# A change to a kernel

A Trainium2 kernel in raw Bass. Each change is traced through the code before it is run; then its result is given, and at the end why.

## The inputs

From the reference program:

~~~python
D_MODEL = 1024
BATCH = 1
SEQ = 512
DEPTH = 1
CHUNK = 64
N_META = 16
LN_EPS = 1e-5
RMS_EPS = 1e-6
HG_HEADS = 8
HG_DK = 128
HG_DV = D_MODEL // HG_HEADS
HG_K_WIDTH = HG_HEADS * HG_DK
HG_V_WIDTH = HG_HEADS * HG_DV
LRU_WIDTH = D_MODEL
LRU_BLOCKS = 8
LRU_BLOCK = LRU_WIDTH // LRU_BLOCKS
CONV_W = 4
LRU_C = 8.0
SPLIT_SIZES = (HG_K_WIDTH, HG_K_WIDTH, HG_V_WIDTH, HG_V_WIDTH, LRU_WIDTH, LRU_WIDTH, D_MODEL, D_MODEL)
IN_COLS = 2 * HG_K_WIDTH + 2 * HG_V_WIDTH + 2 * LRU_WIDTH + 2 * D_MODEL
N_EXPERTS = 64
TOP_K = 6
D_EXPERT = 256
D_SHARED = 256
ROUTED_SCALE = 2.5
EXPERT_BLOCK = 128
DEEPNORM_ALPHA = (2.0 * DEPTH) ** 0.25
DEEPNORM_BETA = (8.0 * DEPTH) ** -0.25
kernel_name = 'hybrid_hgrn2_rglru_moe_block'
~~~

The reference program's inputs, by name, type and shape:

~~~text
x: float32 [1, 512, 1024]
meta_tokens: float32 [16, 1024]
ln_in_g: float32 [1024]
ln_in_b: float32 [1024]
w_in: float32 [1, 1024, 8192]
b_in: float32 [1, 8192]
hg_lb_logits: float32 [2, 1024]
hg_norm_g: float32 [1, 128]
conv_w: float32 [1, 4, 1024]
conv_b: float32 [1, 1024]
lru_wa: float32 [1, 8, 128, 128]
lru_ba: float32 [1, 1024]
lru_wx: float32 [1, 8, 128, 128]
lru_bx: float32 [1, 1024]
lru_lambda: float32 [1, 1024]
w_out: float32 [1, 1024, 1024]
ln1_g: float32 [1, 1024]
ln1_b: float32 [1, 1024]
router_w: float32 [1, 1024, 64]
router_bias: float32 [1, 64]
we_gate: float32 [1, 64, 1024, 256]
we_up: float32 [1, 64, 1024, 256]
we_down: float32 [1, 64, 256, 1024]
ws_gate: float32 [1, 1024, 256]
ws_up: float32 [1, 1024, 256]
ws_down: float32 [1, 256, 1024]
ln2_g: float32 [1, 1024]
ln2_b: float32 [1, 1024]
~~~

## The kernel

This version passes the check below. Parts that the changes do not touch are left out, as marked.

~~~python
from contextlib import ExitStack
import numpy as np
import concourse.bass as bass
from concourse import mybir
P = 128
D = 1024
KB = D // P
META = 16
T = 512
TA = META + T
TT = T // P
HEADS = 8
GROUPS = 8
GQ, GF, GV, GO, GX, GL, GHG, GLRU = range(8)
PAIRS = GROUPS // 2
PARTS = 4
W_ORDER = (GF, GV, GQ, GX, GO, GL, GHG, GLRU)
EARLY = 2
CHUNK = 64
SUB = 16
NSUB = CHUNK // SUB
NCH = T // CHUNK
CONV_W = 4
E = 64
TOP_K = 6
F = 256
SLOTS = 64
EXTRA = T * TOP_K // SLOTS
ITEMS = E + EXTRA
QUAD = 4
QUADS_MAX = ITEMS // QUAD
CHUNK_W = 2048
CHUNKS = 3
RAW = 6
FAR = 4096.0
ALPHA = 2.0 ** 0.25
LN_EPS, RMS_EPS = 1e-5, 1e-6
ROUTED_SCALE = 2.5
GELU_A, GELU_B = 0.044715, 2.0 * 0.7978845608028654
(C_BQ, C_BF, C_BV, C_BG, C_BX, C_BL, C_BHG, C_BLRU, C_NG, C_W0, C_W1, C_W2, C_W3, C_CB, C_BA,
 C_BI) = range(16)
NCOL = 16
ALU = mybir.AluOpType
ACT = mybir.ActivationFunctionType
# ... lines 45 to 48 left out
AX = mybir.AxisListType.X
class Steps:
    def __init__(self, eng, sem, base=0):
        self.eng, self.sem, self.base, self.n = eng, sem, base, 0
    def __call__(self, ins):
        self.n += 1
        ins.then_inc(self.sem, 1)
        self.eng.wait_ge(self.sem, self.base + self.n)
    def add(self, ins):
        self.n += 1
        ins.then_inc(self.sem, 1)
    def sync(self):
        self.eng.wait_ge(self.sem, self.base + self.n)
def program(nc, a, out, stop=9, dbg=None):
    with ExitStack() as whole:
        sems = {}
        def sem(name):
            if name not in sems:
                sems[name] = whole.enter_context(nc.semaphore(name))
            return sems[name]
        top = [(nc.sbuf_base + 63) // 64 * 64]
        def sb(name, shape, dt=F32, at=None):
            size = int(np.prod(shape[1:])) * (2 if dt == BF16 else 4)
            if at is None:
                at = top[0]
                top[0] += (size + 63) // 64 * 64
                assert top[0] <= nc.sbuf_usable_end, (name, top[0])
            return nc.alloc_sbuf_tensor_at(name, shape, dt, offset=at)
        pair = [whole.enter_context(nc.psum_tensor(f"pair{i}", [P, 1024], F32)) for i in range(4)]
# ... lines 78 to 110 left out
def project_out(pe, mem, banks, t, n, j):
    return pe.matmul(banks[2 * (t % 2) + n][:, :], mem["merged"][:, j, t * P:(t + 1) * P],
                     mem["w_raw"][:, j // 2, j % 2, n * 512:(n + 1) * 512], start=(j == 0), stop=(j == HEADS - 1))
def front(nc, a, sem, sb, banks, mem, stop, dbg, top, raw_at, persist, phase, after_w):
    ident, ones, acc, merged, w_raw = (mem[n] for n in ("ident", "ones", "acc", "merged", "w_raw"))
    low, low_end = [raw_at], raw_at + (RAW - 2) * CHUNK_W * 4
    def sb_low(name, shape):
        at = low[0]
        low[0] += int(np.prod(shape[1:])) * 4
        assert low[0] <= low_end
        return sb(name, shape, at=at)
# ... lines 122 to 126 left out
    cols = sb("cols", [P, 2, KB])
    cmask = sb("cmask", [P, CHUNK])
    assert top[0] <= phase
    top[0] = after_w
# ... lines 131 to 134 left out
    def load_params(sp, j, s):
        sp.dma_start(par[s][:], a["head_cols"][j]).then_inc(sem(f"par_here_{s}"), 16)
        sp.dma_start(lw[s][:], a["lru_w"][j]).then_inc(sem(f"lw_here_{s}"), 16)
    def load_pair(sp, j, m):
        sp.dma_start(w_raw[:, m], a["w_in"][j, :, m]).then_inc(sem(f"w_here_{m}"), 16)
    def split_hi(act, j, n):
        act.wait_ge(sem(f"w_here_{n // 2}"), 16 * j + 16)
        act.activation(w[:, n % PARTS, 0], w_raw[:, n // 2, n % 2], ACT.Copy).then_inc(sem("w_hi_ready"), 1)
    def split_lo(pool, j, n):
        pool.wait_ge(sem("w_hi_ready"), GROUPS * j + n + 1)
        pool.tensor_tensor(w[:, n % PARTS, 1], w_raw[:, n // 2, n % 2], w[:, n % PARTS, 0].bitcast(F32),
                           ALU.subtract).then_inc(sem("w_lo_ready"), 1)
    def residual(eng, st, t):
        st(eng.tensor_tensor(acc[:, t], acc[:, t], g_row[:], ALU.mult))
        st(eng.tensor_tensor(acc[:, t], acc[:, t], b_row[:], ALU.add))
    both = top[0]
# ... lines 151 to 171 left out
            for m in range(1, PAIRS):
                load_pair(sp, 0, m)
            sp.dma_start(g_row[:], a["norm_rows"][0:1].broadcast_to([P, D])).then_inc(rows_here, 16)
            sp.dma_start(b_row[:], a["norm_rows"][1:2].broadcast_to([P, D])).then_inc(rows_here, 16)
        @block.vector
        def _(v):
            st = Steps(v, sem("dve_step"))
            st.add(v.memset(ones[:], 1.0))
            for t in range(TT + 1):
                n = P if t < TT else META
                v.wait_ge(x_here[t], 16)
                st.add(v.bn_stats(stats[0:n, t, 0], xin[0:n, t, 0:512]))
                st(v.bn_stats(stats[0:n, t, 1], xin[0:n, t, 512:1024]))
                st(v.bn_aggr(mv[0:n, t], stats[0:n, t]))
                v.tensor_scalar(rs[0:n, t, 0:1], mv[0:n, t, 1:2], LN_EPS, None, ALU.add).then_inc(var_ready, 1)
            for t in range(TT + 1):
                n = P if t < TT else META
                v.wait_ge(std_ready, t + 1)
                st(v.reciprocal(rs[0:n, t, 0:1], rs[0:n, t, 1:2]))
                v.tensor_scalar(acc[:, t] if t < TT else xin[0:n, t], xin[0:n, t], mv[0:n, t, 0:1], rs[0:n, t, 0:1],
                                ALU.subtract, ALU.mult).then_inc(xn_ready, 1)
            v.wait_ge(consts, 64)
            for k in range(KB):
                v.wait_ge(sem("h_ready"), k + 1)
                st(v.tensor_copy(hT[0][:, k], h[k % 4][:]))
                v.tensor_tensor(hT[1][:, k], h[k % 4][:], hT[0][:, k].bitcast(F32), ALU.subtract)\
                 .then_inc(sem("h_split"), 1)
            v.wait_ge(tr_ready, KB + 1)
            for k in range(KB):
                v.tensor_scalar(hTm[:, k], banks[4][:, k * META:(k + 1) * META], cols[:, 0, k:k + 1],
                                cols[:, 1, k:k + 1], ALU.mult, ALU.add)
        @block.scalar
        def _(act):
            for t in range(TT + 1):
                n = P if t < TT else META
                act.wait_ge(var_ready, t + 1)
                act.activation(rs[0:n, t, 1:2], rs[0:n, t, 0:1], ACT.Sqrt).then_inc(std_ready, 1)
            act.wait_ge(consts, 64)
            for k in range(KB):
                act.wait_ge(tr_ready, k + 1)
                if k >= 4:
                    act.wait_ge(sem("h_split"), k - 3)
                act.activation(h[k % 4][:], banks[k % 4][:, 0:T], ACT.Identity, scale=cols[:, 0, k:k + 1],
                               bias=cols[:, 1, k:k + 1]).then_inc(sem("h_ready"), 1)
                if k % 2:
                    split_hi(act, 0, k // 2)
        @block.tensor
        def _(pe):
            pe.wait_ge(consts, 64)
            pe.wait_ge(xn_ready, TT + 1)
            for k in range(KB):
                if k >= 4:
                    pe.wait_ge(sem("h_ready"), k - 3)
                for t in range(TT):
                    last = pe.transpose(banks[k % 4][:, t * P:(t + 1) * P], acc[:, t, k::KB], ident[:])
                last.then_inc(tr_ready, 1)
            for k in range(KB):
                last = pe.transpose(banks[4][:, k * META:(k + 1) * META], xin[0:META, TT, k::KB],
                                    ident[0:META, 0:META])
            last.then_inc(tr_ready, 1)
        @block.gpsimd
        def _(pool):
            for n in range(PARTS):
                split_lo(pool, 0, n)
    if stop <= 1:
        dump(nc, sem, dbg, acc[:, :, :])
        return
    top[0] = both
    low[0] = raw_at
    with nc.Block() as block:
        all_cols = sb("all_cols", [P, 3, HEADS])
        lam = sb("lam", [P, 6, HEADS])
        derived = sb("derived", [P, HEADS, 4])
        own = [sb(f"own{s}", [P, 4]) for s in range(2)]
        sig_f = sb_low("sig_f", [P, TA])
        f = sb_low("f", [P, TA])
        kk = sb_low("kk", [P, TA])
        b = sb_low("b", [P, TA])
        q = sb_low("q", [P, T])
        eq = sb_low("eq", [P, T])
        eb = sb_low("eb", [P, T])
        q_in = sb_low("q_in", [P, T])
        q_st = sb_low("q_st", [P, T])
        k_in = sb_low("k_in", [P, NSUB, NCH, CHUNK])
        k_st = sb("k_st", [P, TA])
        kT = sb("kT", [P, TT, P])
        kTm = sb("kTm", [META, P])
        vt = sb("vt", [P, TT, P])
        vm = sb("vm", [META, P])
        sc = sb("sc", [P, TT, CHUNK])
        S = sb_low("S", [P, NCH, P])
        o2 = sb("o2", [P, T])
        vT = o2
        vTm = sb("vTm", [P, META])
        rms = sb("rms", [P, T])
        y = sb("y", [P, T])
        xr = sb("xr", [P, CONV_W - 1 + TA])
        xc = sb("xc", [P, TA])
        rr = sb("rr", [P, TA])
        ii = sb("ii", [P, TA])
        la = sb("la", [P, TA])
        pp = sb("pp", [P, TA])
        u = sb("u", [P, TA])
        gx = sb("gx", [P, T])
        gt = sb("gt", [P, T])
        sg = [sb(f"sg{i}", [P, T]) for i in range(3)]
        eps = sb("eps", [P, 1])
        BF_, BQ_, BV_, BX_ = banks[0], banks[1], banks[2], banks[3]
        B4, B7 = banks[6], banks[7]
        B5, B6 = banks[4], banks[5]
        halves = lambda t: t[:, :].rearrange("p (t h s) -> p t h s", t=TT, h=2)
        of_half = lambda bank: bank[:, 0:TT * CHUNK].rearrange("p (t s) -> p t s", t=TT)
        chunked = lambda t: t.rearrange("p (c s) -> p c s", c=NCH)
        per_head = ("f_done q_done v_done vt_done x_done o_done l_done hg_done lru_done kt_done ri_done sc_done "
                    "kv_done out_done rms_done").split()
        pe_sem = {n: sem("pe_" + n) for n in per_head}
        @block.sync
        def _(sp):
            sp.dma_start(all_cols[:], a["all_cols"]).then_inc(sem("all_cols_here"), 16)
            def load_head(j, s, params=True):
                for m in range(PAIRS):
                    if m < 2:
                        sp.wait_ge(sem("w_lo_ready"), GROUPS * (j - 1) + 6 + 2 * m)
                        sp.wait_ge(sem("all_cols_here"), 16)
                    load_pair(sp, j, m)
                    if m == 0 and params:
                        load_params(sp, j, s)
            load_head(1, 1)
            with sp.Fori(1, HEADS // 2) as r:
                for s in range(2):
                    load_head(2 * r + s, s)
            load_head(HEADS, 0, False)
        @block.tensor
        def _(pe):
            for name in ("o_taken", "ri_taken", "l_taken", "hg_taken", "lru_taken"):
                pe.sem_inc(sem(name), 1)
            with pe.Fori(0, HEADS // 2) as r:
                for s in range(2):
                    j = 2 * r + s
                    def project(bank, g, meta_at=None, after=None):
                        n = W_ORDER.index(g)
                        pe.wait_ge(sem("w_lo_ready"), GROUPS * j + n + 1)
                        for k in range(KB):
                            for m, (pw, ph) in enumerate(((0, 0), (0, 1), (1, 0))):
                                last = pe.matmul(bank[:, 0:T], w[:, n % PARTS, pw, k * P:(k + 1) * P], hT[ph][:, k],
                                                 start=(k == 0 and m == 0), stop=(k == KB - 1 and m == 2))
                        if meta_at is not None:
                            if after:
                                pe.wait_ge(sem(after), j + 1)
                            for k in range(KB):
                                last = pe.matmul(B7[:, meta_at:meta_at + META], w_raw[:, n // 2, n % 2, k * P:(k + 1) * P],
                                                 hTm[:, k], start=(k == 0), stop=(k == KB - 1))
                        return last
                    pe.wait_ge(sem("o_taken"), j + 1)
                    pe.wait_ge(sem("ri_taken"), j + 1)
                    project(BF_, GF, 0).then_inc(pe_sem["f_done"], 1)
                    pe.wait_ge(sem("hg_taken"), j + 1)
                    project(BV_, GV, 64, "f_taken").then_inc(pe_sem["v_done"], 1)
                    pe.wait_ge(sem("l_taken"), j + 1)
                    project(BQ_, GQ).then_inc(pe_sem["q_done"], 1)
                    pe.wait_ge(sem("v_taken"), j + 1)
                    for t in range(TT):
                        pe.transpose(BV_[:, t * P:(t + 1) * P], vT[:, t * P:(t + 1) * P], ident[:])
                    pe.transpose(B7[0:META, 128:256], vTm[:], ident[:]).then_inc(pe_sem["vt_done"], 1)
                    pe.wait_ge(sem("lru_taken"), j + 1)
                    project(BX_, GX, 16, "vt_taken").then_inc(pe_sem["x_done"], 1)
                    pe.wait_ge(sem("f_taken"), j + 1)
                    project(BF_, GO).then_inc(pe_sem["o_done"], 1)
                    pe.wait_ge(sem("qk_ready"), j + 1)
                    for t in range(TT):
                        pe.transpose(B4[:, t * P:(t + 1) * P], k_st[:, META + t * P:META + (t + 1) * P], ident[:])
                    pe.wait_ge(sem("x_taken"), j + 1)
                    pe.transpose(B7[0:META, 256:384], k_st[:, 0:META], ident[:]).then_inc(pe_sem["kt_done"], 1)
                    pe.wait_ge(sem("q_taken"), j + 1)
                    project(BQ_, GL).then_inc(pe_sem["l_done"], 1)
                    pe.wait_ge(sem("xc_ready"), j + 1)
                    pe.wait_ge(sem(f"lw_here_{s}"), 16 * r + 16)
                    pe.wait_ge(sem("kt_taken"), j + 1)
                    for i, bank in enumerate((B5, B6)):
                        pe.matmul(bank[:, 0:T], lw[s][:, i], xc[:, META:TA], start=True, stop=True)
                        last = pe.matmul(B7[:, 32 + 16 * i:48 + 16 * i], lw[s][:, i], xc[:, 0:META],
                                         start=True, stop=True)
                    last.then_inc(pe_sem["ri_done"], 1)
                    pe.wait_ge(sem("kt_taken"), j + 1)
                    for c in range(NCH):
                        t, h0 = c // 2, CHUNK * (c % 2)
                        for i in range(NSUB):
                            last = pe.matmul(B4[h0:h0 + CHUNK, t * CHUNK + i * SUB:t * CHUNK + (i + 1) * SUB],
                                             k_in[:, i, c], q_in[:, c * CHUNK + i * SUB:c * CHUNK + (i + 1) * SUB],
                                             start=True, stop=True)
                    last.then_inc(pe_sem["sc_done"], 1)
                    pe.wait_ge(sem("ri_taken"), j + 2)
                    pe.matmul(B7[:, 384:512], kTm[:], vm[:], start=True, stop=True)
                    for c in range(NCH - 1):
                        t, h0 = c // 2, CHUNK * (c % 2)
                        last = pe.matmul((B5, B6)[c % 2][:, t * P:(t + 1) * P], kT[h0:h0 + CHUNK, t],
                                         vt[h0:h0 + CHUNK, t], start=True, stop=True)
                    last.then_inc(pe_sem["kv_done"], 1)
                    pe.wait_ge(sem("vt_taken"), j + 1)
                    project(BV_, GHG).then_inc(pe_sem["hg_done"], 1)
                    pe.wait_ge(sem("sc_ready"), j + 1)
                    pe.wait_ge(sem("S_ready"), j + 1)
                    for c in range(NCH):
                        t, h0 = c // 2, CHUNK * (c % 2)
                        o = (B4, B6)[c % 2][:, t * CHUNK:(t + 1) * CHUNK]
                        pe.matmul(o, vt[h0:h0 + CHUNK, t], sc[h0:h0 + CHUNK, t], start=True, stop=False)
                        last = pe.matmul(o, S[:, c], q_st[:, c * CHUNK:(c + 1) * CHUNK], start=False, stop=True)
                    last.then_inc(pe_sem["out_done"], 1)
                    pe.wait_ge(sem("x_taken"), j + 1)
                    project(BX_, GLRU).then_inc(pe_sem["lru_done"], 1)
                    pe.wait_ge(sem("o2_ready"), j + 1)
                    pe.matmul(B5[:, 0:T], ones[:], o2[:], start=True, stop=True).then_inc(pe_sem["rms_done"], 1)
            for name in ("o_taken", "l_taken", "hg_taken", "lru_taken"):
                pe.wait_ge(sem(name), HEADS + 1)
            for j in range(HEADS):
                if j % 2 == 0:
                    pe.wait_ge(sem(f"w_here_{j // 2}"), 16 * (HEADS + 1))
                if j == HEADS - 1:
                    pe.wait_ge(sem("merged_done"), HEADS)
                for t in range(EARLY):
                    for n in range(2):
                        last = project_out(pe, mem, banks, t, n, j)
            last.then_inc(sem("mix_done"), EARLY)
        @block.scalar
        def _(act):
            act.wait_ge(sem("eps_ready"), 1)
            act.wait_ge(sem("lam_ready"), 1)
            act.activation(lam[:, 1], lam[:, 0], ACT.Exp)
            act.activation(derived[:, :, 0], derived[:, :, 1], ACT.Sigmoid).then_inc(sem("elam_ready"), 1)
            with act.Fori(0, HEADS // 2) as r:
                for s in range(2):
                    j = 2 * r + s
                    c = lambda n: par[s][:, n:n + 1]
                    act.wait_ge(sem(f"par_here_{s}"), 16 * r + 16)
                    act.wait_ge(pe_sem["f_done"], j + 1)
                    act.activation(sig_f[:, 0:META], B7[:, 0:META], ACT.Sigmoid, bias=c(C_BF))
                    act.activation(sig_f[:, META:TA], BF_[:, 0:T], ACT.Sigmoid, bias=c(C_BF)).then_inc(sem("f_taken"), 1)
                    split_hi(act, j, 4)
                    act.wait_ge(sem("f_ready"), j + 1)
                    act.activation(u[:], f[:], ACT.Ln).then_inc(sem("lf_ready"), 1)
                    act.wait_ge(pe_sem["v_done"], j + 1)
                    act.activation(vTm[:], B7[:, 64:64 + META], ACT.Identity, bias=c(C_BV))
                    act.activation(vT[:], BV_[:, 0:T], ACT.Identity, bias=c(C_BV)).then_inc(sem("v_taken"), 1)
                    split_hi(act, j, 5)
                    act.wait_ge(pe_sem["q_done"], j + 1)
                    act.activation(eq[:], BQ_[:, 0:T], ACT.Sigmoid, bias=c(C_BQ)).then_inc(sem("sigq_ready"), 1)
                    split_hi(act, j, 6)
                    act.wait_ge(pe_sem["vt_done"], j + 1)
                    act.activation(vm[:], B7[0:META, 128:256], ACT.Copy)
                    act.activation(vt[:].rearrange("p t c -> p (t c)"), BV_[:, 0:T], ACT.Copy).then_inc(sem("vt_taken"), 1)
                    act.wait_ge(sem("args_ready"), j + 1)
                    act.activation(eq[:], eq[:], ACT.Exp)
                    act.activation(eb[:], b[:, META:TA], ACT.Exp)
                    for i in range(NSUB):
                        n = SUB * (i + 1)
                        act.activation(k_in[:, i, :, 0:n], k_in[:, i, :, 0:n], ACT.Exp)
                    act.activation(k_st[:], k_st[:], ACT.Exp).then_inc(sem("exps_ready"), 1)
                    act.wait_ge(pe_sem["x_done"], j + 1)
                    act.activation(xr[:, 3:3 + META], B7[:, 16:16 + META], ACT.Identity, bias=c(C_BX))
                    act.activation(xr[:, 3 + META:3 + TA], BX_[:, 0:T], ACT.Identity, bias=c(C_BX)).then_inc(sem("x_taken"), 1)
                    split_hi(act, j, 7)
                    act.wait_ge(pe_sem["o_done"], j + 1)
                    act.activation(sg[0][:], BF_[:, 0:T], ACT.Sigmoid, bias=c(C_BG)).then_inc(sem("sigo_ready"), 1)
                    split_hi(act, j + 1, 0)
                    act.wait_ge(pe_sem["kt_done"], j + 1)
                    act.activation(kTm[:], B7[0:META, 256:384], ACT.Copy)
                    act.activation(kT[:].rearrange("p t c -> p (t c)"), B4[:, 0:T], ACT.Copy).then_inc(sem("kt_taken"), 1)
                    act.wait_ge(pe_sem["l_done"], j + 1)
                    act.activation(gx[:], BQ_[:, 0:T], ACT.Identity, bias=c(C_BL)).then_inc(sem("l_taken"), 1)
                    split_hi(act, j + 1, 1)
                    act.wait_ge(pe_sem["ri_done"], j + 1)
                    act.activation(rr[:, 0:META], B7[:, 32:48], ACT.Sigmoid, bias=c(C_BA))
                    act.activation(rr[:, META:TA], B5[:, 0:T], ACT.Sigmoid, bias=c(C_BA))
                    act.activation(ii[:, 0:META], B7[:, 48:64], ACT.Sigmoid, bias=c(C_BI))
                    act.activation(ii[:, META:TA], B6[:, 0:T], ACT.Sigmoid, bias=c(C_BI)).then_inc(sem("ri_taken"), 1)
                    act.wait_ge(sem("ri_taken"), j + 2)
                    act.wait_ge(sem("gelu_arg"), j + 1)
                    act.activation(gt[:], gt[:], ACT.Sigmoid, scale=GELU_B).then_inc(sem("gelu_sig"), 1)
                    act.activation(la[:], rr[:], ACT.Exp, scale=own[s][:, 2:3])
                    act.activation(pp[:], rr[:], ACT.Tanh, scale=own[s][:, 3:4]).then_inc(sem("a_ready"), 1)
                    act.wait_ge(pe_sem["hg_done"], j + 1)
                    act.activation(sg[1][:], BV_[:, 0:T], ACT.Sigmoid, bias=c(C_BHG)).then_inc(sem("hg_taken"), 1)
                    split_hi(act, j + 1, 2)
                    act.wait_ge(pe_sem["out_done"], j + 1)
                    act.activation(halves(o2)[:, :, 0], of_half(B4), ACT.Square)
                    act.activation(halves(o2)[:, :, 1], of_half(B6), ACT.Square).then_inc(sem("o2_ready"), 1)
                    act.wait_ge(pe_sem["lru_done"], j + 1)
                    act.activation(sg[2][:], BX_[:, 0:T], ACT.Sigmoid, bias=c(C_BLRU)).then_inc(sem("lru_taken"), 1)
                    split_hi(act, j + 1, 3)
                    act.wait_ge(sem("u2_ready"), j + 1)
                    act.activation(pp[:], pp[:], ACT.Sqrt, scale=2.0).then_inc(sem("u_root"), 1)
                    act.wait_ge(pe_sem["rms_done"], j + 1)
                    act.activation(rms[:], B5[:, 0:T], ACT.Sqrt, bias=eps[:], scale=1.0 / P).then_inc(sem("rms_ready"), 1)
        @block.vector
        def _(v):
            N = 42
            st0 = Steps(v, sem("dve2_step"))
            st0.add(v.memset(k_in[:], 0.0))
            st0.add(v.memset(xr[:, 0:3], 0.0))
            v.memset(eps[:], RMS_EPS).then_inc(sem("eps_ready"), 1)
            v.wait_ge(sem("all_cols_here"), 16)
            st0(v.tensor_scalar(lam[:, 5], all_cols[:, 0], -1.0, None, ALU.mult))
            st0.add(v.tensor_scalar(lam[:, 2], lam[:, 5], 0.0, None, ALU.max))
            st0.add(v.tensor_tensor(derived[:, :, 1], all_cols[:, 1], all_cols[:, 2], ALU.subtract))
            st0(v.tensor_tensor(lam[:, 0], lam[:, 5], all_cols[:, 0], ALU.min))
            v.sem_inc(sem("lam_ready"), 1)
            v.wait_ge(sem("elam_ready"), 1)
            e_, t_, s2, ac = lam[:, 1], lam[:, 3], lam[:, 4], lam[:, 5]
            st0.add(v.tensor_scalar(derived[:, :, 1], derived[:, :, 0], -1.0, 1.0, ALU.mult, ALU.add))
            st0(v.tensor_scalar(t_, e_, 2.0, None, ALU.add))
            st0(v.reciprocal(t_, t_))
            st0(v.tensor_tensor(t_, t_, e_, ALU.mult))
            st0(v.tensor_tensor(s2, t_, t_, ALU.mult))
            st0(v.tensor_scalar(ac, s2, 2.0 / 15, 2.0 / 13, ALU.mult, ALU.add))
            for n in (11, 9, 7, 5, 3, 1):
                st0(v.tensor_tensor(ac, ac, s2, ALU.mult))
                st0(v.tensor_scalar(ac, ac, 2.0 / n, None, ALU.add))
            st0(v.tensor_tensor(ac, ac, t_, ALU.mult))
            st0(v.tensor_tensor(ac, ac, lam[:, 2], ALU.add))
            st0.add(v.tensor_scalar(derived[:, :, 2], ac, -8.0, None, ALU.mult))
            st0(v.tensor_scalar(derived[:, :, 3], ac, 8.0, None, ALU.mult))
            v.wait_ge(sem("rows_here"), 32)
            for t in range(TT // 2):
                residual(v, st0, t)
            with v.Fori(0, HEADS // 2) as r:
                for s in range(2):
                    j = 2 * r + s
                    st = Steps(v, sem("dve2_step"), N * j + st0.n)
                    c = lambda n: par[s][:, n:n + 1]
                    v.wait_ge(sem(f"par_here_{s}"), 16 * r + 16)
                    st(v.tensor_copy(own[s][:], derived[:, bass.ds(j, 1)].rearrange("p a n -> p (a n)")))
                    v.wait_ge(sem("f_taken"), j + 1)
                    st(v.tensor_scalar(f[:], sig_f[:], own[s][:, 1:2], own[s][:, 0:1], ALU.mult, ALU.add))
                    v.tensor_scalar(kk[:], f[:], -1.0, 1.0, ALU.mult, ALU.add).then_inc(sem("f_ready"), 1)
                    v.wait_ge(sem("lf_ready"), j + 1)
                    st(v.tensor_tensor_scan(b[:], reset[:], u[:], 0.0, ALU.mult, ALU.add))
                    b4 = b[:, META:TA].rearrange("p (c i s) -> p c i s", c=NCH, i=NSUB)
                    mid = b4[:, :, :, SUB // 2 - 1:SUB // 2]
                    bc = chunked(b[:, META:TA])
                    for i in range(NSUB):
                        n = SUB * (i + 1)
                        st.add(v.tensor_tensor(k_in[:, i, :, 0:n], mid[:, :, i].broadcast_to([P, NCH, n]),
                                               bc[:, :, 0:n], ALU.subtract))
                    st.add(v.tensor_tensor(chunked(k_st[:, META:TA]), bc[:, :, CHUNK - 1:CHUNK].broadcast_to([P, NCH, CHUNK]),
                                           bc, ALU.subtract))
                    st.add(v.tensor_tensor(k_st[:, 0:META], b[:, META - 1:META].broadcast_to([P, META]), b[:, 0:META],
                                           ALU.subtract))
                    v.wait_ge(sem("sigq_ready"), j + 1)
                    v.scalar_tensor_tensor(q[:], BQ_[:, 0:T], c(C_BQ), eq[:], ALU.add, ALU.mult).then_inc(sem("q_taken"), 1)
                    v.wait_ge(sem("q_taken"), j + 1)
                    st.add(v.tensor_tensor(eq[:].rearrange("p (c i s) -> p (c i) s", c=NCH, i=NSUB),
                                           b4.rearrange("p c i s -> p (c i) s"),
                                           mid.rearrange("p c i s -> p (c i) s").broadcast_to([P, NCH * NSUB, SUB]),
                                           ALU.subtract))
                    st.sync()
                    v.sem_inc(sem("args_ready"), 1)
                    v.wait_ge(sem("exps_ready"), j + 1)
                    st.add(v.tensor_tensor(q_in[:], q[:], eq[:], ALU.mult))
                    st.add(v.tensor_tensor(q_st[:], q[:], eb[:], ALU.mult))
                    kc = chunked(kk[:, META:TA])
                    for i in range(NSUB):
                        n = SUB * (i + 1)
                        st.add(v.tensor_tensor(k_in[:, i, :, 0:n], k_in[:, i, :, 0:n], kc[:, :, 0:n], ALU.mult))
                    st(v.tensor_tensor(k_st[:], k_st[:], kk[:], ALU.mult))
                    v.sem_inc(sem("qk_ready"), 1)
                    v.wait_ge(sem("x_taken"), j + 1)
                    st(v.tensor_scalar(xc[:], xr[:, 3:3 + TA], c(C_W3), c(C_CB), ALU.mult, ALU.add))
                    for i in range(3):
                        ins = v.scalar_tensor_tensor(xc[:], xr[:, i:i + TA], c(C_W0 + i), xc[:], ALU.mult, ALU.add)
                        if i < 2:
                            st(ins)
                        else:
                            ins.then_inc(sem("xc_ready"), 1)
                    v.wait_ge(sem("sigo_ready"), j + 1)
                    v.scalar_tensor_tensor(sg[0][:], BF_[:, 0:T], c(C_BG), sg[0][:], ALU.add, ALU.mult).then_inc(sem("o_taken"), 1)
                    v.wait_ge(sem("l_taken"), j + 2)
                    st(v.tensor_tensor(gt[:], gx[:], gx[:], ALU.mult))
                    st(v.tensor_scalar(gt[:], gt[:], GELU_A, 1.0, ALU.mult, ALU.add))
                    v.tensor_tensor(gt[:], gt[:], gx[:], ALU.mult).then_inc(sem("gelu_arg"), 1)
                    v.wait_ge(pe_sem["sc_done"], j + 1)
                    v.tensor_tensor(sc[:], B4[:, 0:TT * CHUNK].rearrange("p (t c) -> p t c", t=TT),
                                    cmask[:].rearrange("p (a c) -> p a c", a=1).broadcast_to([P, TT, CHUNK]),
                                    ALU.mult).then_inc(sem("sc_ready"), 1)
                    v.wait_ge(pe_sem["kv_done"], j + 1)
                    st(v.tensor_copy(S[:, 0], B7[:, 384:512]))
                    for n in range(1, NCH):
                        ins = v.scalar_tensor_tensor(S[:, n], S[:, n - 1], eb[:, n * CHUNK - 1:n * CHUNK],
                                                     (B5, B6)[(n - 1) % 2][:, (n - 1) // 2 * P:((n - 1) // 2 + 1) * P], ALU.mult, ALU.add)
                        if n < NCH - 1:
                            st(ins)
                        else:
                            ins.then_inc(sem("S_ready"), 1)
                    v.wait_ge(sem("ri_taken"), j + 2)
                    v.wait_ge(sem("a_ready"), j + 1)
                    st.add(v.tensor_tensor(ii[:], ii[:], xc[:], ALU.mult))
                    st(v.tensor_scalar(u[:], pp[:], 1.0, None, ALU.add))
                    st(v.reciprocal(u[:], u[:]))
                    v.tensor_tensor(pp[:], pp[:], u[:], ALU.mult).then_inc(sem("u2_ready"), 1)
                    v.wait_ge(sem("gelu_sig"), j + 1)
                    st(v.tensor_tensor(gx[:], gx[:], gt[:], ALU.mult))
                    v.wait_ge(sem("u_root"), j + 1)
                    st(v.tensor_tensor(u[:], pp[:], ii[:], ALU.mult))
                    st(v.tensor_tensor_scan(pp[:], la[:], u[:], 0.0, ALU.mult, ALU.add))
                    st(v.tensor_tensor(gx[:], gx[:], pp[:, META:TA], ALU.mult))
                    v.wait_ge(sem("lru_taken"), j + 2)
                    st(v.tensor_tensor(gx[:], gx[:], sg[2][:], ALU.mult))
                    v.wait_ge(sem("rms_ready"), j + 1)
                    st(v.reciprocal(y[:], rms[:]))
                    for h, bank in enumerate((B4, B6)):
                        st(v.scalar_tensor_tensor(halves(y)[:, :, h], of_half(bank), c(C_NG), halves(y)[:, :, h],
                                                  ALU.mult, ALU.mult))
# ... lines 583 to 591 left out
        def _(pool):
            gst = Steps(pool, sem("pool_step"))
            pool.wait_ge(sem("rows_here"), 32)
            for t in range(TT // 2, TT):
                residual(pool, gst, t)
            pool.sem_inc(sem("residual_done"), 1)
            with pool.Fori(0, HEADS) as j:
                for n in range(PARTS, GROUPS):
                    split_lo(pool, j, n)
                for n in range(PARTS):
                    split_lo(pool, j + 1, n)
    if stop <= 2:
        dump(nc, sem, dbg, merged[:, :, :])
def load_chunk(sp, a, raw, sem, slot, expert, c):
    src = a["w_gate_up"][expert, :, c] if c < 2 else a["w_down"][expert]
    return sp.dma_start(raw[:, slot], src).then_inc(sem(f"raw_here_{slot}"), 16)
def out_and_route(nc, a, sem, sb, banks, pair, mem, stop, dbg):
# ... lines 609 to 621 left out
    before = sb("before", [P, P])
# ... lines 623 to 628 left out
    with nc.Block() as block:
        @block.sync
        def _(sp):
            sp.dma_start(g1[:], a["norm_rows"][2:3].broadcast_to([P, D])).then_inc(sem("ln1_here"), 16)
            sp.dma_start(b1[:], a["norm_rows"][3:4].broadcast_to([P, D])).then_inc(sem("ln1_here"), 16)
            for t, n in ((rw, "router_w"), (rbias, "router_bias"), (before, "before"), (before2, "before2"),
                         (steps64, "steps64"), (steps4, "steps4"), (e_col, "e_col"), (iota, "iota"),
                         (onehot, "onehot")):
                src = a[n].broadcast_to([P, E]) if n == "router_bias" else a[n]
                sp.dma_start(t[:], src).then_inc(sem("route_here"), 16)
            sp.dma_start(ws_gu[:], a["ws_gate_up"]).then_inc(sem("shared_here"), 16)
            sp.dma_start(ws_dn[:], a["ws_down"]).then_inc(sem("shared_here"), 16)
            for n in range(RAW - 2):
                load_chunk(sp, a, raw, sem, n, n // CHUNKS, n % CHUNKS)
# ... lines 643 to 660 left out
            def normed(t):
                v.wait_ge(sem("std1_ready"), t + 1)
                st(v.reciprocal(rs[:, t, 0:1], rs[:, t, 1:2]))
                st(v.tensor_scalar(acc[:, t], acc[:, t], mv[:, t, 0:1], rs[:, t, 0:1], ALU.subtract, ALU.mult))
                st(v.tensor_tensor(acc[:, t], acc[:, t], g1[:], ALU.mult))
                v.tensor_tensor(acc[:, t], acc[:, t], b1[:], ALU.add).then_inc(sem("h1_ready"), 1)
            def mixed(t):
                v.wait_ge(sem("mix_done"), t + 1)
                v.scalar_tensor_tensor(acc[:, t], acc[:, t], ALPHA, pair[t % 2][:, :], ALU.mult, ALU.add)\
                 .then_inc(sem("mix_taken"), 1)
                v.wait_ge(sem("mix_taken"), t + 1)
                st.add(v.bn_stats(stats[:, t, 0], acc[:, t, 0:512]))
                st(v.bn_stats(stats[:, t, 1], acc[:, t, 512:1024]))
                st(v.bn_aggr(mv[:, t], stats[:, t]))
                v.tensor_scalar(rs[:, t, 0:1], mv[:, t, 1:2], LN_EPS, None, ALU.add).then_inc(sem("var1_ready"), 1)
# ... lines 676 to 683 left out
        def _(pool):
            for t in range(TT):
                pool.wait_ge(sem("x_hi_ready"), t + 1)
                pool.tensor_tensor(x_lo[:, t], acc[:, t].rearrange("p (q k) -> p k q", k=KB), x_hi[:, t].bitcast(F32),
                                   ALU.subtract)
        @block.scalar
        def _(act):
            def root(t):
                act.wait_ge(sem("var1_ready"), t + 1)
                act.activation(rs[:, t, 1:2], rs[:, t, 0:1], ACT.Sqrt).then_inc(sem("std1_ready"), 1)
            for t in range(EARLY):
                root(t)
            for t in range(TT):
# ... lines 697 to 702 left out
                act.activation(h1T[:, :, t * P:(t + 1) * P], pair[2 + t % 2][:, :].rearrange("p (k c) -> p k c", k=KB),
                               ACT.Copy).then_inc(sem("h1T_taken"), 1)
    sc = sb("scores", [P, TT, E])
    bs = sb("biased", [P, TT, E])
    top8 = sb("top8", [P, TT, 8])
# ... lines 708 to 723 left out
    with nc.Block() as block:
        R, PO, W_, SM = banks[0], banks[1], banks[6], banks[7]
        @block.sync
        def _(sp):
            for n in range(RAW - 2, RAW):
                load_chunk(sp, a, raw, sem, n, n // CHUNKS, n % CHUNKS)
        @block.tensor
        def _(pe):
# ... lines 732 to 744 left out
            for t in range(TT):
                for u in range(t):
                    pe.matmul(PO[:, t * E:(t + 1) * E], ones[:], chosen[:, u, 0], start=(u == 0), stop=False)
                last = pe.matmul(PO[:, t * E:(t + 1) * E], before[:], chosen[:, t, 0], start=(t == 0), stop=True)
            last.then_inc(sem("place_done"), 1)
            for t in range(TT):
# ... lines 751 to 754 left out
            for t in range(TT):
                if t == 1:
                    pe.wait_ge(sem("further_ready"), 1)
                    pe.matmul(SM[:, 1:2], before2[:], cnt[:, 1:2], start=True, stop=True).then_inc(sem("start_done"), 1)
                if t == 2:
                    pe.wait_ge(sem("pw_ready"), 1)
# ... lines 761 to 772 left out
            for t in range(TT):
                o = R[:, t * ITEMS:(t + 1) * ITEMS]
                pe.matmul(o, pwT[0:E, t], onehot[0:E], start=True, stop=False)
                pe.matmul(o, ones[0:E], base[0:E], start=False, stop=True)
            for t in range(TT):
                pe.matmul(W_[:, t * ITEMS:(t + 1) * ITEMS], pwT[E:P, t], onehot[E:P], start=True, stop=True)
            pe.matmul(SM[0:1, 0:ITEMS], e_col[0:E], onehot[0:E], start=True, stop=True)
            pe.matmul(SM[0:1, ITEMS:ITEMS + 1], ones[0:E, 0:1], cnt[0:E, 1:2], start=True, stop=True)\
              .then_inc(sem("tables_done"), 1)
        @block.scalar
        def _(act):
            act.wait_ge(sem("logits_done"), 1)
            act.activation(sc[:].rearrange("p t e -> p (t e)"), R[:, 0:TT * E], ACT.Sigmoid).then_inc(sem("scores_ready"), 1)
            for j in range(2):
                act.wait_ge(sem("shared_up_done"), j + 1)
                act.activation(aT[:, j], banks[2 + j][:, :], ACT.Silu).then_inc(sem("silu_ready"), 1)
            act.wait_ge(sem("pwT_done"), 1)
            act.activation(pwT[:].rearrange("p t c -> p (t c)"), PO[:, :], ACT.Copy).then_inc(sem("pwT_ready"), 1)
        @block.vector
        def _(v):
# ... lines 793 to 795 left out
            v.wait_ge(sem("scores_ready"), 1)
            st(v.tensor_tensor(bs[:], sc[:], each(rbias[:].rearrange("p (a e) -> p a e", a=1)), ALU.add))
            for t in range(TT):
                st.add(v.max(top8[:, t], bs[:, t]))
# ... lines 800 to 811 left out
            v.tensor_copy(chosen[:, :, 1], chosen[:, :, 0]).then_inc(sem("chosen_ready"), 1)
            st(v.tensor_tensor(sc[:], sc[:], chosen[:, :, 0], ALU.mult))
            st(v.tensor_reduce(norm[:, :, 0], sc[:], AX, ALU.add))
            st(v.reciprocal(norm[:, :, 1], norm[:, :, 0]))
            st(v.tensor_scalar(norm[:, :, 1], norm[:, :, 1], ROUTED_SCALE, None, ALU.mult))
            st(v.tensor_tensor(pw[:, :, E:2 * E], sc[:], each(norm[:, :, 1:2]), ALU.mult))
            v.wait_ge(sem("place_done"), 1)
            v.scalar_tensor_tensor(pw[:, :, 0:E], PO[:, 0:TT * E].rearrange("p (t e) -> p t e", t=TT), FAR,
# ... lines 820 to 858 left out
def experts(nc, a, sem, sb, banks, pair, mem, stop, dbg):
# ... lines 860 to 870 left out
    ST = [sb(f"ST{n}", [P, TT, P], F32R) for n in range(QUAD)]
# ... lines 872 to 875 left out
    GU, TR, WC, Y = banks[0], banks[1], banks[6], (pair[2], pair[3])
    TURN = banks[2:4]
    SUM = banks[4:8]
    XG = (banks[6], banks[7], banks[2], banks[3])
    LD = 1216
    flat = lambda x: x.rearrange("p a s -> p (a s)")
    def quads(eng):
        return eng.value_load(mem["quads"][0:1, 0:1], min_val=E // QUAD, max_val=QUADS_MAX)
    with nc.Block() as block:
# ... lines 885 to 887 left out
            def load(i, u, expert):
                for c in range(CHUNKS):
                    sp.wait_ge(sem(f"hi{c}_ready"), i - 1)
                    sp.wait_ge(sem(f"lo{c}_dve"), i - 1)
                    sp.wait_ge(sem(f"lo{c}_pool"), i - 1)
                    sp.wait_ge(sem("two_here"), 16)
                    load_chunk(sp, a, raw, sem, (CHUNKS * u + c) % RAW, expert, c)
# ... lines 895 to 905 left out
        def _(pe):
            def split_here(i, c):
                for name in (f"hi{c}_ready", f"lo{c}_dve", f"lo{c}_pool"):
                    pe.wait_ge(sem(name), i + 1)
            def gather(r):
                pe.wait_ge(sem("S_half"), r + 1)
                for k in range(KB):
                    if k >= 4:
                        pe.wait_ge(sem("xg_act" if k % 2 == 0 else "xg_dve"), 4 * r + k // 2 - 1)
                    for part in range(2):
                        for t in range(TT):
                            last = pe.matmul(XG[k % 4][:, part * 256:(part + 1) * 256], x_parts[part][:, t, k],
                                             Sr[:, t].rearrange("p u s -> p (u s)"), start=(t == 0), stop=(t == TT - 1))
                    last.then_inc(sem("x_done"), 1)
            def gate_up(i, u):
                for c in range(2):
                    split_here(i, c)
                    for k in range(KB // 2):
                        for part in range(2):
                            last = pe.matmul(GU[:, :], flat(xg[:, u, (KB // 2) * c + k]),
                                             split[c][:, part, k * 2 * F:(k + 1) * 2 * F],
                                             start=(c == 0 and k == 0 and part == 0),
                                             stop=(c == 1 and k == KB // 2 - 1 and part == 1))
                    last.then_inc(sem("gate_up_half"), 1)
            def turn(i):
                pe.wait_ge(sem("gu_ready"), i + 1)
                for m in range(4):
                    last = pe.matmul(TR[:, m * SLOTS:(m + 1) * SLOTS], gu[:, m * P:(m + 1) * P], two[:],
                                     start=True, stop=True)
                last.then_inc(sem("tr_done"), 1)
            def down(i, u):
                pe.wait_ge(sem("a_in_ready"), i + 1)
                split_here(i, 2)
                if u >= 2:
                    pe.wait_ge(sem("y_ready"), i)
                for n in range(2):
                    for j in range(2):
                        for part in range(2):
                            last = pe.matmul(Y[u % 2][:, n * 512:(n + 1) * 512], flat(a_in[:, j]),
                                             split[2][:, part, j * D + n * 512:j * D + (n + 1) * 512],
                                             start=(j == 0 and part == 0), stop=(j == 1 and part == 1))
                last.then_inc(sem("y_done"), 1)
            def scatter(q, g0, g1):
                for g in range(g0, g1):
                    t, n = g // 2, g % 2
                    pe.wait_ge(sem("sum_free"), 2 * TT * q + g + 1)
                    for u in range(QUAD):
                        last = pe.matmul(SUM[g % 4][:, :], ST[u][:, t], y[u][:, n * 512:(n + 1) * 512],
                                         start=(u == 0), stop=(u == QUAD - 1))
                    last.then_inc(sem("sum_done"), 1)
            def slots_turned(q):
                pe.wait_ge(sem("S_built"), q + 1)
                pe.wait_ge(sem("sum_free"), 2 * TT * q + 2 * TT + 4)
                for u in range(QUAD):
                    for t in range(TT):
                        at = (u % 2) * 512 + t * P
                        pe.transpose(TURN[u // 2].bitcast(BF16)[:, at:at + P], flat(Sb[:, t, u]), ident_b[:])
                        last = pe.matmul(WC[:, (u * TT + t) * 3:(u * TT + t) * 3 + 3], flat(Sb[:, t, u]),
                                         weight_of[:, bass.ds(QUAD * q + u, 1), t], start=True, stop=True)
                last.then_inc(sem("st_done"), 1)
            pe.wait_ge(sem("two_here"), 16)
# ... lines 967 to 1000 left out
        def here(eng, q, u, c):
            n = CHUNKS * u + c
            eng.wait_ge(sem(f"raw_here_{n % RAW}"), 16 * (2 * q + n // RAW) + 16)
            return raw[:, n % RAW]
        def xg_out(k):
            return xg[:, :, k].rearrange("p u a s -> p a u s")
        def xg_in(k):
            return XG[k % 4].rearrange("p (a u s) -> p a u s", a=2, u=QUAD)
        @block.scalar
        def _(act):
            def split_hi(q, u, c):
                act.activation(split[c][:, 0], here(act, q, u, c), ACT.Copy).then_inc(sem(f"hi{c}_ready"), 1)
            def y_first(q, i, u):
                act.wait_ge(sem("wcol_ready"), q + 1)
                act.wait_ge(sem("y_done"), i + 2)
                act.activation(y[u][0:SLOTS], Y[u % 2][0:SLOTS, :], ACT.Copy, scale=wcol[0:SLOTS, u:u + 1])\
                   .then_inc(sem("y_hi_ready"), 1)
            def take_x(r, k0, k1):
                for k in range(k0, k1, 2):
                    act.wait_ge(sem("x_done"), KB * r + k + 1)
                    act.activation(xg_out(k), xg_in(k), ACT.Copy).then_inc(sem("xg_act"), 1)
# ... lines 1022 to 1048 left out
        def split_lo(eng, q, u, c, cols, name):
            eng.wait_ge(sem(f"hi{c}_ready"), QUAD * q + u + 1)
            n = CHUNKS * u + c
            eng.tensor_tensor(split[c][:, 1, cols], raw[:, n % RAW, cols], split[c][:, 0, cols].bitcast(F32),
                              ALU.subtract).then_inc(sem(name), 1)
        @block.vector
        def _(v):
            def build(r):
                at = slot_of[:, bass.ds(QUAD * r, QUAD)].rearrange("p u t -> p t u")\
                    .rearrange("p t (u s) -> p t u s", s=1)
                row = iota[:].rearrange("p (t u s) -> p t u s", t=1, u=1)
                v.tensor_tensor(Sr[:], row.broadcast_to([P, TT, QUAD, SLOTS]), at.broadcast_to([P, TT, QUAD, SLOTS]),
                                ALU.is_equal).then_inc(sem("S_half"), 1)
            def lo(q, u, c):
                split_lo(v, q, u, c, slice(0, LD), f"lo{c}_dve")
            def take_x(r, k0, k1):
                for k in range(k0, k1, 2):
                    v.wait_ge(sem("x_done"), KB * r + k + 1)
                    v.tensor_copy(xg_out(k), xg_in(k)).then_inc(sem("xg_dve"), 1)
            def y_second(i, u):
                v.wait_ge(sem("y_hi_ready"), i + 1)
                v.scalar_tensor_tensor(y_rest[SLOTS:P], Y[u % 2][0:SLOTS, :], wcol[0:SLOTS, u:u + 1],
                                       y[u][0:SLOTS].bitcast(F32), ALU.mult, ALU.subtract).then_inc(sem("y_rest"), 1)
                v.wait_ge(sem("y_rest"), i + 1)
                v.scalar_tensor_tensor(y[u][SLOTS:P], Y[u % 2][SLOTS:P, :], wcol[SLOTS:P, u:u + 1],
                                       y_rest[SLOTS:P], ALU.mult, ALU.add).then_inc(sem("y_ready"), 1)
            def add_up(q, g0, g1):
                for g in range(g0, g1):
                    v.wait_ge(sem("sum_done"), 2 * TT * q + g + 1)
                    part = acc[:, g // 2, (g % 2) * 512:(g % 2 + 1) * 512]
                    v.tensor_tensor(part, part, SUM[g % 4][:, :], ALU.add).then_inc(sem("sum_free"), 1)
# ... lines 1080 to 1122 left out
            def lo(q, u, c):
                split_lo(pool, q, u, c, slice(LD, CHUNK_W), f"lo{c}_pool")
            def copies(r):
                for m in range(2):
                    ins = pool.tensor_copy(Sb[:, :, :, m], Sr[:].bitcast(F32))
                ins.then_inc(sem("S_built"), 1)
# ... lines 1129 to 1155 left out
        def _(sp):
            sp.dma_start(g2[:], a["norm_rows"][4:5].broadcast_to([P, D])).then_inc(sem("ln2_here"), 16)
            sp.dma_start(b2[:], a["norm_rows"][5:6].broadcast_to([P, D])).then_inc(sem("ln2_here"), 16)
            for t in range(TT):
                sp.wait_ge(sem("out_ready"), t + 1)
                sp.dma_start(out[t * P:(t + 1) * P], acc[:, t]).then_inc(sem("stored"), 16)
            sp.wait_ge(sem("stored"), 16 * TT)
        @block.scalar
        def _(act):
            for t in range(TT):
                act.wait_ge(sem("var2_ready"), t + 1)
                act.activation(rs[:, t, 1:2], rs[:, t, 0:1], ACT.Sqrt).then_inc(sem("std2_ready"), 1)
# ... lines 1168 to 1170 left out
            def stats_of(t):
                st(v.bn_stats(stats[:, t, 0], acc[:, t, 0:512]))
                st(v.bn_stats(stats[:, t, 1], acc[:, t, 512:1024]))
                st(v.bn_aggr(mv[:, t], stats[:, t]))
                v.tensor_scalar(rs[:, t, 0:1], mv[:, t, 1:2], LN_EPS, None, ALU.add).then_inc(sem("var2_ready"), 1)
# ... lines 1176 to 1185 left out
def dump(nc, sem, dbg, ap):
    with nc.Block() as block:
        @block.sync
        def _(sp):
            sp.dma_start(dbg, ap).then_inc(sem("dumped"), 16)
            sp.wait_ge(sem("dumped"), 16)
def layout(i):
# ... lines 1193 to 1210 left out
    w["ident"] = np.eye(P, dtype=np.float32)
    s, t = np.arange(P)[:, None] % CHUNK, np.arange(CHUNK)[None]
    w["cmask"] = (s <= t).astype(np.float32)
    r = np.ones((P, TA), np.float32)
    r[:, 0] = 0
    r[:, META::CHUNK] = 0
    w["reset"] = r
    w["router_w"] = i["router_w"][0].reshape(P, KB, E)
# ... lines 1219 to 1226 left out
    w["onehot"] = np.concatenate([np.tile(np.eye(E, dtype=np.float32), (2, 1)), np.zeros((P, EXTRA), np.float32)], axis=1)
    w["two"] = np.tile(np.eye(SLOTS, dtype=np.float32), (2, 1))
# ... lines 1229 to 1233 left out
def kernel(**inputs):
    import concourse.bacc as bacc
    from concourse.bass_utils import run_bass_kernel_spmd
    arrays = {f"in_{n}": v for n, v in layout({n: np.asarray(v) for n, v in inputs.items()}).items()}
    nc = bacc.Bacc("TRN2", target_bir_lowering=False, num_devices=1)
    aps = {n[3:]: nc.dram_tensor(n, v.shape, mybir.dt.from_np(v.dtype), kind="ExternalInput").ap()
           for n, v in arrays.items()}
    out = nc.dram_tensor("out", (T, D), F32, kind="ExternalOutput").ap()
    program(nc, aps, out)
    result = run_bass_kernel_spmd(nc, [arrays], core_ids=[0])
    return result.results[0]["out"].reshape(1, T, D)
~~~

## The check

Each version is built for the chip and then run in the instruction-level simulator with its race detector on. The run must end, and the outputs must be finite and agree with the reference within bounds. A version can fail by a data race, a semaphore race, a deadlock, NaN or inf, wrong values, a read of memory that it has not written, or a refusal by the build. The simulator fills memory that was never written with NaN and refuses most reads of bytes that still belong to an earlier tile.

## Change 1, to the kernel above

~~~diff
--- before.py
+++ after.py
@@ -369,13 +369,16 @@
                     last.then_inc(pe_sem["kv_done"], 1)
                     pe.wait_ge(sem("vt_taken"), j + 1)
                     project(BV_, GHG).then_inc(pe_sem["hg_done"], 1)
+                    outs = [(B4, B6)[c % 2][:, c // 2 * CHUNK:(c // 2 + 1) * CHUNK] for c in range(NCH)]
                     pe.wait_ge(sem("sc_ready"), j + 1)
                     pe.wait_ge(sem("S_ready"), j + 1)
                     for c in range(NCH):
                         t, h0 = c // 2, CHUNK * (c % 2)
-                        o = (B4, B6)[c % 2][:, t * CHUNK:(t + 1) * CHUNK]
-                        pe.matmul(o, vt[h0:h0 + CHUNK, t], sc[h0:h0 + CHUNK, t], start=True, stop=False)
-                        last = pe.matmul(o, S[:, c], q_st[:, c * CHUNK:(c + 1) * CHUNK], start=False, stop=True)
+                        pe.matmul(outs[c], vt[h0:h0 + CHUNK, t], sc[h0:h0 + CHUNK, t], start=(t == 0), stop=False,
+                                  skip_group_check=True)
+                    for c in range(NCH):
+                        last = pe.matmul(outs[c], S[:, c], q_st[:, c * CHUNK:(c + 1) * CHUNK], start=False,
+                                         stop=(c // 2 == TT - 1), skip_group_check=True)
                     last.then_inc(pe_sem["out_done"], 1)
                     pe.wait_ge(sem("x_taken"), j + 1)
                     project(BX_, GLRU).then_inc(pe_sem["lru_done"], 1)
~~~

### Trace

1. The diff has one hunk, in the tensor block after `hg_done`.
 - It adds `outs`, eight PSUM views over `(B4, B6)`, each [128, 64], at columns `c // 2 * CHUNK`.
 - It keeps the waits on `sc_ready` and `S_ready`.
 - It splits one loop of paired matmuls into two loops. The first is vt by sc with `start=(t == 0), stop=False`; the second is S by q_st with `start=False, stop=(c // 2 == TT - 1)`. Both get `skip_group_check=True`.
 - `out_done` stays on the last matmul. No semaphore count changes.

2. Indices. For c=0, `outs[0]` is B4 columns 0..63. For c=1 it is B6 0..63, for c=3 B6 64..127, and for c=7 B6 192..255. The old `o` used `t = c // 2` with the same slices, so the addresses are equal. `outs` uses only names already bound (B4, B6, CHUNK, NCH), and the comprehension's c is its own. `last` is now set only in the second loop, whose c=7 comes last. These operands close.

3. Do the accumulate bits permit a single start per bank? The first loop in order:
 - c=0 has t=0, so start is True on B4. c=1 has t=0, so start is True on B6.
 - c=2 to 7 have start False.

 The Trainium skill's PSUM page states that `first_mm` clears the bits of the whole 2 KiB bank on the quadrants written, and that a later matmul without it overwrites where the bit is clear. The stationary operand `vt[h0:h0 + CHUNK, t]` is [64, 128], so M is 128 and all four quadrants are cleared. At c=2, B4 columns 64..127 held score products with bits set from the `sc_done` matmuls; c=0 cleared those bits, so c=2 overwrites. c=4 and c=6 do the same at 128 and 192, and c=3, 5, 7 in B6 over the old kv products. Stale data is not added.

4. Would a start by one chunk wipe another's partial sum? That page warns about two groups open in one bank that both use `first_mm`. The only start in B4 is c=0, before any other chunk has written; the only one in B6 is c=1, likewise. No start follows in the second loop. When its c=0 runs, the bits at columns 0..63 are set, so S by q_st is added; c=5 adds onto B6 128..191, and c=7 onto 192..255. Every output gets exactly two terms. This is the page's idiom of one `first_mm` per bank with disjoint columns.

5. Do different row tiles meet in one bank? Even c uses rows 0..63 and writes B4; odd c uses rows 64..127 and writes B6. So c=0 and c=1 running together target different banks, and c=2 returns to the row tile of c=0. The second loop uses the full 128 rows of S, so its c=0 shares row groups with the preceding c=6 and c=7. The skill states that matmuls start and complete in program order. No two half-height row tiles share a bank.

6. Can another engine touch B4 or B6 meanwhile? The vector engine reads B4 for `sc` and increments `sc_ready` on that instruction. It reads B6 while building S and increments `S_ready` at n=7; the earlier S steps are each waited through `st`. Both waits still precede the first matmul at value j+1. The scalar engine's B6 read for `ii` ends at `ri_taken`, which the tensor queue waited on at j+2 before the kv products. All first-loop operands are covered too: vt by the `vt_taken` wait and sc by `sc_ready`.

7. Does `out_done` still cover both banks? It fires on c=7 in B6; the last B4 write is c=6, just before it in program order, and order of completion holds on this engine. The scalar squares wait for `out_done` at j+1 and read columns 0..255 of both banks, all written.

8. Group flags. Stop is True only at c=6 and c=7, once per bank, after the last matmul there. The skill measured that `last_mm` has no effect on hardware. The regions for c=0 to 5 never carry a stop of their own, and every one of these matmuls has `skip_group_check=True`. Its handling is not shown; this is the remaining uncertainty.

9. Weighing: no ordering is removed, addresses and term counts match the old loop, and the bits give overwrite then add. The riskiest access is c=2's start-False write to B4 over old scores, closed by `start=(t == 0)` at c=0 clearing the whole bank. The forecast is a pass.

Verdict before the run: it passes the check (chance of passing: 91 in 100).

### Result

The version passed the check. It also gave the right result on a Trainium2 chip.

## Why change 1 passed

A near version failed with a data race:

~~~text
PsumBankConflict: PSUM bank conflict (core 0): PE WRITE(pair2) and the earlier DVE READ(pair2) both use PSUM bank 5, partitions 0-31, and nothing orders them: the earlier instruction is DVE instruction #121 and engine PE is only synchronized with DVE instructions through #116.
[cut]
~~~

From that version to this one:

~~~diff
--- before.py
+++ after.py
@@ -372,9 +372,9 @@
                     outs = [(B4, B6)[c % 2][:, c // 2 * CHUNK:(c // 2 + 1) * CHUNK] for c in range(NCH)]
                     pe.wait_ge(sem("sc_ready"), j + 1)
+                    pe.wait_ge(sem("S_ready"), j + 1)
                     for c in range(NCH):
                         t, h0 = c // 2, CHUNK * (c % 2)
                         pe.matmul(outs[c], vt[h0:h0 + CHUNK, t], sc[h0:h0 + CHUNK, t], start=(t == 0), stop=False,
                                   skip_group_check=True)
-                    pe.wait_ge(sem("S_ready"), j + 1)
                     for c in range(NCH):
                         last = pe.matmul(outs[c], S[:, c], q_st[:, c * CHUNK:(c + 1) * CHUNK], start=False,
~~~

The split gathers all vt-by-sc matmuls, which need `sc` but not `S`, into a first loop. That makes it tempting to wait for `S_ready` only before the second loop, but the first loop also writes B6 (`banks[5]`), which the vector engine is still reading as `(B5, B6)[(n - 1) % 2]` while it builds S.

What keeps it right is `pe.wait_ge(sem("S_ready"), j + 1)` ahead of the first loop. `S_ready` rises at n=7, and each earlier S step is waited on through `st`.

The near version moved only that wait below the first loop. Its message names a PE write and a DVE read of pair2, bank 5, with PE synchronized only through #116. The write is likely c=1, the first into B6. #116 is likely the `sc` product; counting on from it, #121 would be the n=4 step, which reads B6.

The rule, from the PSUM page and the message, is that two engines may not use one bank and quadrant unordered.

The accumulation holds by the same page: one start per bank clears its bits, later chunks overwrite disjoint columns, and the second loop adds.

The trace in hindsight. The forecast was right. Step 6 decided it: it found that the S build reads B6 and that `S_ready` precedes the first matmul.

Step 3 is false in "held score products with bits set from the `sc_done` matmuls" for B4 columns 64..127. Every score matmul has `start=True`, which clears the bank's bits on its two quadrants, so afterwards only columns 240..255 keep set bits there. The old data remains, c=2 still overwrites, and the conclusion stands.

Step 8 left the handling of `skip_group_check=True` open; the clean run settles that it is accepted here. The chip run confirms the right result with one start per bank.

To carry over. When a split loop starts PSUM writes earlier than the operand a wait is named for, check whether that wait also guards another engine's reads of the same bank. For one start per bank, check that it comes first there and that the columns are disjoint.
